# A change to a kernel

A Trainium2 kernel in raw Bass. Each change is traced through the code before it is run; then its result is given, and at the end why.

## The inputs

From the reference program:

~~~python
D_MODEL = 1024
BATCH = 1
SEQ = 256
DEPTH = 2
DEC_BATCH = 8
DEC_SEQ = 1
PAST_LEN = 1024
PAGE_SIZE = 128
GM_GROUPS = 4
GM_GROUP_DIM = D_MODEL // 16
W_A = GM_GROUPS * GM_GROUP_DIM
GM_CHUNK = 128
MLA_HEADS = 4
MLA_NOPE = 64
MLA_ROPE = 32
MLA_V = 64
MLA_Q_RANK = D_MODEL // 4
MLA_KV_RANK = D_MODEL // 8
W_B = MLA_HEADS * MLA_V
MLA_SCALE = (MLA_NOPE + MLA_ROPE) ** -0.5
ROPE_THETA = 10000.0
Q_BLOCK = 128
GDN_HEADS = 4
GDN_DK = 64
GDN_DV = 64
W_C = GDN_HEADS * GDN_DV
QKV_DIM = GDN_HEADS * (2 * GDN_DK + GDN_DV)
CONV_W = 4
GDN_CHUNK = 64
MEM_TOKENS = 256
MEM_HEADS = 4
MEM_DIM = 64
W_M = MEM_HEADS * MEM_DIM
N_BRANCH = 4
BR_WIDTH = 256
N_GROUPS = 4
EXPERTS_PER_GROUP = 8
N_EXPERTS = N_GROUPS * EXPERTS_PER_GROUP
TOP_K = 2
D_EXPERT = D_MODEL // 4
EPS = 1e-6
IN_SPLITS = (2 * W_A, MLA_Q_RANK, MLA_KV_RANK, MLA_ROPE, QKV_DIM, W_C, GDN_HEADS, GDN_HEADS, W_M, N_BRANCH * D_MODEL)
IN_DIM = sum(IN_SPLITS)
~~~

The reference program's inputs, by name, type and shape:

~~~text
x_prompt: float32 [1, 256, 1024]
mem_prompt: float32 [1, 256, 1024]
x_sample: float32 [8, 1, 1024]
cache_mla_ckv: float32 [2, 80, 128, 128]
cache_mla_kr: float32 [2, 80, 128, 32]
cache_mem_k: float32 [2, 8, 256, 4, 64]
cache_mem_v: float32 [2, 8, 256, 4, 64]
state_gdn: float32 [2, 8, 4, 64, 64]
state_conv: float32 [2, 8, 3, 768]
page_table: int32 [8, 8]
norm1_g: float32 [2, 1024]
w_in: float32 [2, 1024, 6312]
gm_norm_g: float32 [2, 256]
gm_ws: float32 [2, 4, 128, 128]
gm_b: float32 [2, 4, 128]
mla_cq_g: float32 [2, 256]
mla_w_uq: float32 [2, 256, 4, 96]
mla_qn_g: float32 [2, 64]
mla_qr_g: float32 [2, 32]
mla_ckv_g: float32 [2, 128]
mla_kr_g: float32 [2, 32]
mla_w_uk: float32 [2, 128, 4, 64]
mla_kn_g: float32 [2, 64]
mla_w_uv: float32 [2, 128, 4, 64]
gdn_conv_w: float32 [2, 4, 768]
gdn_a_log: float32 [2, 4]
gdn_dt_bias: float32 [2, 4]
gdn_out_g: float32 [2, 64]
mem_norm_g: float32 [2, 1024]
mem_w_kv: float32 [2, 1024, 512]
mem_qn_g: float32 [2, 64]
mem_kn_g: float32 [2, 64]
w_branch: float32 [2, 4, 256, 1024]
w_out: float32 [2, 1024, 1024]
norm2_g: float32 [2, 1024]
moe_wg: float32 [2, 1024, 4]
moe_bg: float32 [2, 4]
moe_we: float32 [2, 1024, 32]
moe_be: float32 [2, 32]
moe_w_gate: float32 [2, 32, 1024, 256]
moe_w_up: float32 [2, 32, 1024, 256]
moe_w_down: float32 [2, 32, 256, 1024]
~~~

## The kernel

This version passes the check below. Parts that the changes do not touch are left out, as marked.

~~~python
from contextlib import ExitStack
import numpy as np
import concourse.bass as bass
from concourse import mybir
F32 = mybir.dt.float32
F32R = mybir.dt.float32r
I32 = mybir.dt.int32
U32 = mybir.dt.uint32
ALU = mybir.AluOpType
ACT = mybir.ActivationFunctionType
AX = mybir.AxisListType
P = 128
# ... lines 13 to 92 left out
HOME, LOADS = plan()
# ... lines 94 to 251 left out
def project(nc, A, E, l, F):
# ... lines 253 to 255 left out
    with E["Phase"]("proj") as ph:
        S = ph.sem
# ... lines 258 to 275 left out
        def _(sp):
            if l == 0:
# ... lines 278 to 280 left out
                for i in range(2):
                    ks = slice(half * i, half * i + half)
                    sp.dma_start(xT[:, ks], A["xT"][:, ks]).then_inc(S(f"x{i}_loaded"), 16)
            sp.dma_start(wtm[:], A["w_tm"][l]).then_inc(S("wtm_loaded"), 16)
            sp.dma_start(E["vec"][:], A["vec"][l]).then_inc(S("vec_loaded"), 16)
            for i in range(2):
                sp.dma_start(wfm[i][:], A["w_fm"][l, i]).then_inc(S(f"wfm{i}_loaded"), 16)
# ... lines 288 to 295 left out
            with sp.Fori(1, FM_N // 2) as t:
                for i in range(2):
                    tile = A["w_fm"][l, 2 * t + i]
                    sp.wait_ge(S(f"w{i}_split"), t)
                    sp.dma_start(wfm[i][:], tile).then_inc(S(f"wfm{i}_loaded"), 16)
            for i in range(2):
                gate_load(sp, S, A, l, F, i, i)
            for i in range(2):
                sp.wait_ge(S(f"gw{i}_loaded"), 16)
# ... lines 305 to 309 left out
        def _(dve):
# ... lines 311 to 316 left out
            for i in range(2):
                ks = slice(half * i, half * i + half)
                if l == 0:
                    dve.wait_ge(S(f"x{i}_loaded"), 16)
# ... lines 321 to 344 left out
            def split(t):
                for i in range(2):
                    if not isinstance(t, int) or t > 0:
                        dve.wait_ge(S(f"fm{i}_done"), t)
                    dve.wait_ge(S(f"wfm{i}_loaded"), 16 * t + 16)
# ... lines 350 to 480 left out
def gate_load(sp, S, A, l, F, slot, tile, used=None):
# ... lines 482 to 484 left out
    sp.dma_start(F["wf"][slot][:], src).then_inc(S(f"gw{slot}_loaded"), 16)
def gate_multiply(pe, S, E, F, slot, loads, to, copied=None):
    if not isinstance(loads, int) or loads:
        pe.wait_ge(S(f"gw{slot}_loaded"), 16 * loads)
# ... lines 489 to 502 left out
        S = ph.sem
# ... lines 504 to 775 left out
        S = ph.sem
# ... lines 777 to 1024 left out
def mla_decode(nc, A, E, l, B, F):
# ... lines 1026 to 1031 left out
    with E["Phase"]("mlad") as ph:
        S = ph.sem
# ... lines 1034 to 1068 left out
        def _(sp):
# ... lines 1070 to 1075 left out
            for i in range(2):
                sp.wait_ge(S(f"gw{i}_loaded"), 32)
# ... lines 1078 to 1236 left out
def gdn(nc, A, E, l, F):
# ... lines 1238 to 1240 left out
    with E["Phase"]("gdn") as ph:
        S = ph.sem
# ... lines 1243 to 1277 left out
        def _(sp):
# ... lines 1279 to 1295 left out
            for i in range(2):
                sp.wait_ge(S(f"gw{i}_loaded"), 4 * GDN_TILES)
            sp.wait_ge(S("stored"), 80)
        @ph.b.tensor
        def _(pe):
# ... lines 1301 to 1333 left out
            def fill(n, into):
                for _ in range(n):
                    r, k = filled["tile"], filled["k"]
                    if k == 0:
                        pe.wait_ge(S(f"gw{r % 4}_loaded"), 16 * (r // 4 + (r % 4 >= 2)))
# ... lines 1339 to 1623 left out
                 "gs_ready")
            step(v.tensor_copy(gs[:, :, 3 * HD], gb[0:N, 0, 2, :]), "gs_ready")
            step(v.tensor_copy(gs[:, :, 3 * HD + 1], e1[0:N, 1, 2, :]), "gs_ready")
            qv, kvec, beta, eg = rs[:, 0:HD], rs[:, HD:2 * HD], rs[:, 3 * HD:3 * HD + 1], rs[:, 3 * HD + 1:GS]
            wide = [P, 16, HD]
            def decode_values():
                dve.wait_ge(S("rs_done"), 1)
                step(v.tensor_copy(rs[:], bank[5][:, RS:RS + GS]))
                step(tt(v16[:], rs[:, 2 * HD:3 * HD].rearrange("p (a b) -> p a b", a=4),
                        C("mv").unsqueeze(2).to_broadcast([P, 4, 16]), ALU.mult))
                step(red(oX[:, 0, :], v16[:].rearrange("p a b -> p b a"), AX.X, ALU.add))
                dve.wait_ge(S("state_loaded"), 16)
                step(tt(pr[:], st[:], kvec.unsqueeze(1).to_broadcast(wide), ALU.mult))
            def decode_new_value():
                step(red(v16[:, 1, :], pr[:], AX.X, ALU.add))
                step(ts(v16[:, 0, :], v16[:, 0, :], eg, beta, ALU.mult, ALU.mult))
                step(stt(v16[:, 2, :], oX[:, 0, :], beta, v16[:, 0, :], ALU.mult, ALU.subtract))
            def decode_output():
                step(tt(pr[:, 0, :], qv, kvec, ALU.mult))
                step(red(sc1[:, 0:1], pr[:, 0, :], AX.X, ALU.add))
                step(ts(v16[:, 1, :], v16[:, 1, :], eg, None, ALU.mult))
                step(stt(v16[:, 3, :], v16[:, 2, :], sc1[:, 0:1], v16[:, 1, :], ALU.mult, ALU.add))
                step(tt(oX[:], C("m16").unsqueeze(2).to_broadcast([P, 16, 16]),
                        v16[:, 3, :].unsqueeze(1).to_broadcast([P, 16, 16]), ALU.mult), "oX_ready")
            for j in range(2):
                dve.wait_ge(S("kv_ready"), j + 1)
                step(tt(Rr[:, j], kv[:, j, 256:512].rearrange("p (h e) -> p h e", h=H),
                        gb[:, 0, j].unsqueeze(2).to_broadcast([P, H, HD]), ALU.mult))
                if j:
                    step(tt(pr[:], st[:], qv.unsqueeze(1).to_broadcast(wide), ALU.mult))
                dve.wait_ge(S("kS_done"), j + 1)
                for par in range(2):
                    w = wG[:, 1, j].rearrange("p (a b) -> p b a", b=2)[:, par].unsqueeze(2).to_broadcast([P, 2, HD])
                    step(tt(by_parity(u[:, 1], par), bank[par][:, 0:P].rearrange("p (a e) -> p a e", a=2), w,
                            ALU.mult))
                step(tt(Rr[:, j], Rr[:, j], u[:, 1], ALU.subtract), "R_ready", wait=False)
                decode_new_value() if j else decode_values()
                dve.wait_ge(S("u_done"), j + 1)
                u4 = bank[2][:, 0:H * HD].rearrange("p (h e) -> p h e", h=H)
                step(v.tensor_copy(u[:, 0], u4), "u_ready", wait=False)
                step(tt(u[:, 1], u4, wG[:, 2, j].unsqueeze(2).to_broadcast([P, H, HD]), ALU.mult), "u_ready",
                     wait=False)
                if j:
                    decode_output()
                else:
                    step(red(v16[:, 0, :], pr[:], AX.X, ALU.add))
                dve.wait_ge(S("o_done"), j + 1)
                for par in range(2):
                    o = HD * par
                    p4 = bank[3 + par][o:o + HD, 0:256].rearrange("p (a t) -> p a t", a=2)
                    step(v.tensor_copy(oT[o:o + HD, :, P * j:P * j + P], p4))
                    step(tt(oT[o:o + HD, :, P * j:P * j + P], oT[o:o + HD, :, P * j:P * j + P],
                            bank[5][o:o + HD, 0:256].rearrange("p (a t) -> p a t", a=2), ALU.add), "o_read")
                dve.wait_ge(S("ku_done"), j + 1)
                for h in range(H):
                    o, a = HD * (h % 2), h // 2
                    step(stt(ST[o:o + HD, a, :], ST[o:o + HD, a, :], EG[o:o + HD, j, h, P - 1:P],
                             bank[2][o:o + HD, KU + HD * a:KU + HD * a + HD], ALU.mult, ALU.add), "state_ready")
            dve.wait_ge(S("os_done"), 1)
            step(v.tensor_copy(oT[:, :, NP_TOK:T], bank[0][:, OS:OS + 2 * N].rearrange("p (t n) -> p t n", t=2)))
            step(tt(osq[:], oT[:], oT[:], ALU.mult), "osq_ready")
            step(stt(oT[:], oT[:], V("gdn_g"), zg[:], ALU.mult, ALU.mult))
def mix(nc, A, E, l, F):
    xT, brT, bank = (E[k] for k in ("xT", "brT", "bank"))
    g0, gT = F["g0"], F["gT"]
    with E["Phase"]("mix") as ph:
        S = ph.sem
        w = F["wbr"]
        wo = [ph.sb(f"wo{i}", [P, KT, P]) for i in range(4)]
        mixT = ph.sb("mixT", [P, KT, T])
        wrt = ph.sb("wrt", [P, KT, 36])
        warm = ph.sb("warm", [P, 1])
        identr = ph.sb("identr", [P, P], F32R)
        sq = [ph.sb(f"sq{i}", [P, T]) for i in range(2)]
        parts = [[ph.sb(f"part{i}{s}", [P, T], F32R) for s in range(2)] for i in range(2)]
        xTM = E["xTM"]
        def gates(dt, b, n):
            first = 4 * dt + b
            if isinstance(dt, int):
                return (g0 if first < MLA_TILES else gT)[:, first % MLA_TILES:first % MLA_TILES + n, :]
# ... lines 1704 to 1712 stand in the diff
                    sp.wait_ge(S(f"p{s}_done"), 4 * i)
                    sp.dma_start(w[s][:], src).then_inc(S(f"w{s}_loaded"), 16)
            def piece(v, j, slot, release):
                at = slice(TILE // 2 * (j % 2), TILE // 2 * (j % 2) + TILE // 2)
# ... lines 1717 to 1729 stand in the diff
            def pair(i):
                for s in range(2):
                    if not isinstance(i, int):
                        pe.wait_ge(S(f"w{s}_loaded"), 16 * i)
                        pe.wait_ge(S(f"p{s}_read"), 4 * i)
                    for b in range(4):
                        for k in range(2):
                            mm = pe.matmul(bank[4 * s + b][:, 0:T], w[s][:, 2 * b + k, :], brT[:, 2 * b + k, :],
                                           start=k == 0, stop=k == 1)
                        mm.then_inc(S(f"p{s}_done"), 1)
            pair(0)
            with pe.Fori(1, KT // 2) as i:
                pair(i)
            def follow(k):
                pe.wait_ge(S("sq_ready"), k + 1)
                for c, (t0, n) in enumerate(CHUNKS):
                    mm = pe.matmul(bank[RT_SQUARES + c][0:n, 0:1], sq[k % 2][:, t0:t0 + n], E["ones"][:, 0:1],
                                   start=k == 0, stop=k == KT - 1)
                mm.then_inc(S("ss_done"), 1)
                pe.matmul(bank[RT_LOGITS][0:36, 0:T], wrt[:, k, :], xT[:, k, :], start=k == 0, stop=k == KT - 1)
                for part in range(2):
                    pe.wait_ge(S("split_ready"), 2 * k + part + 1)
                    if k:
                        pe.wait_ge(S(f"part{part}_copied"), 2 * k)
                    for c, (t0, n) in enumerate(CHUNKS):
                        mm = pe.transpose(bank[2 + part][0:n, P * c:P * c + P].bitcast(F32R),
                                          parts[part][k % 2][:, t0:t0 + n], identr[:])
                    mm.then_inc(S(f"part{part}_turned"), 1)
            pe.wait_ge(S("mix_ready"), KT)
            pe.wait_ge(S("wrt_ready"), 1)
            pe.wait_ge(S("identr_ready"), 1)
            for dt in range(KT):
                i = dt % 4
                pe.wait_ge(S(f"wo{i}_loaded"), 16 * (dt // 4) + 16)
                if dt >= 2:
                    pe.wait_ge(S("x_ready"), dt - 1)
                for k in range(KT):
                    mm = pe.matmul(bank[dt % 2][:, 0:T], wo[i][:, k, :], mixT[:, k, :], start=k == 0, stop=k == KT - 1)
                mm.then_inc(S("o_done"), 1)
                if dt:
                    follow(dt - 1)
            follow(KT - 1)
        @ph.b.scalar
        def _(act):
            def sigmoid(dt):
                nc.scalar.activation(gates(dt, 0, 4), gates(dt, 0, 4), ACT.Sigmoid).then_inc(S("gates_ready"), 1)
            sigmoid(0)
            sigmoid(1)
            with act.Fori(2, KT) as dt:
                sigmoid(dt)
            nc.scalar.activation(warm[:], E["epsc"][:], ACT.Sqrt).then_inc(S("root_here"), 1)
            act.wait_ge(S("tail_set"), 1)
            for k in range(KT):
                at = slice(P * k, P * k + P)
                for part in range(2):
                    act.wait_ge(S(f"part{part}_turned"), k + 1)
                    nc.scalar.copy(xTM[:, 2 * part:2 * part + 2, at],
                                   bank[2 + part][:, 0:2 * P].rearrange("p (c d) -> p c d", c=2))\
                        .then_inc(S(f"part{part}_copied"), 1)
                    nc.scalar.copy(xTM[32 * part:32 * part + NS_TOK, 4, at], bank[2 + part][0:NS_TOK, 2 * P:3 * P])\
                        .then_inc(S(f"part{part}_copied"), 1)
        @ph.b.vector
        def _(dve):
            tt = nc.vector.tensor_tensor
            def pair(i):
                for s in range(2):
                    dt = 2 * i + s
                    dve.wait_ge(S("gates_ready"), dt + 1)
                    for b in range(4):
                        g = gates(dt, b, 1).squeeze(1)
                        dve.wait_ge(S(f"p{s}_done"), 4 * i + b + 1)
                        tt(g, g, bank[4 * s + b][:, 0:T], ALU.mult).then_inc(S(f"p{s}_read"), 1)
                    dve.wait_ge(S(f"p{s}_read"), 4 * i + 4)
                    lo, hi = gates(dt, 0, 2), gates(dt, 2, 2)
                    tt(lo, lo, hi, ALU.add).then_inc(S("halved"), 1)
                    dve.wait_ge(S("halved"), dt + 1)
                    a, b = (gates(dt, x, 1).squeeze(1) for x in range(2))
                    out = mixT[:, dt, :] if isinstance(dt, int) else mixT[:, bass.ds(dt, 1), :].squeeze(1)
                    tt(out, a, b, ALU.add).then_inc(S("mix_ready"), 1)
            pair(0)
            nc.vector.memset(xTM[:, 4, :].bitcast(F32), 0.0).then_inc(S("tail_set"), 1)
            nc.vector.tensor_copy(identr[:], E["C"]("ident")).then_inc(S("identr_ready"), 1)
            dve.wait_ge(S("wrt_loaded"), 16)
            tt(wrt[:], wrt[:], E["V"]("g2", 0, KT).unsqueeze(2).to_broadcast([P, KT, 36]), ALU.mult)\
# ... lines 1814 to 1853 left out
        mla(nc, A, E, l, dict(F, gT=g0, at=0, spare=reused[:, z + 2 * w:], **rows))
# ... lines 1855 to 1861 left out
    gdn(nc, A, E, l, dict(F, at=DECODE_TILES))
    memory(nc, A, E, l, dict(F, at=DECODE_TILES + GDN_TILES))
# ... lines 1864 to 1874 left out
def moe(nc, A, E, l):
# ... lines 1876 to 1881 left out
    with E["Phase"]("moe") as ph:
        S = ph.sem
# ... lines 1884 to 1936 left out
        def _(sp):
# ... lines 1938 to 1943 left out
            for v, j, slot, release in [LOADS[4], *LOADS[8:]]:
# ... lines 1945 to 1952 left out
                for g in range(4):
                    if kind == "base":
                        into, src = ring[slot][g], A["w_x"][l, 4 * b + g, i][:, at]
                        sp.dma_start(into, src).then_inc(S(f"w{slot}_loaded"), 16)
                    else:
                        e, used = held[g]
                        sp.dma_start(ring[slot][g][:], A["w_x"][l, e, i][:, at], cond=used)\
                            .then_inc(S(f"w{slot}_loaded"), 16)
# ... lines 1961 to 1966 left out
        def _(pe):
# ... lines 1968 to 2013 left out
            def weights_here(v, j):
                slot, use = HOME[v, j]
                if use > (slot in IN_MIX):
                    pe.wait_ge(S(f"w{slot}_loaded"), 64 * (use - (slot in IN_MIX)))
# ... lines 2018 to 2334 left out
def arrange(I):
# ... lines 2336 to 2348 left out
    return {
# ... lines 2350 to 2382 left out
        "w_out": f(I["w_out"].reshape(L, KT, P, KT, P).transpose(0, 3, 2, 1, 4)),
        "w_rt": f(np.concatenate([I["moe_wg"], I["moe_we"]], -1).reshape(L, KT, P, 36).transpose(0, 2, 1, 3)),
# ... lines 2385 to 2404 left out
    A = {n: nc.dram_tensor("in_" + n, a.shape, mybir.dt.from_np(a.dtype), kind="ExternalInput").ap()
         for n, a in arrays.items()}
    for n, shape in OUTS.items():
        A[n] = nc.dram_tensor(n, shape, F32, kind="ExternalOutput").ap()
    build(nc, A)
    return restore(run_bass_kernel_spmd(nc, [{"in_" + n: a for n, a in arrays.items()}], core_ids=[0]).results[0])
~~~

## The check

Each version is built for the chip and then run in the instruction-level simulator with its race detector on. The run must end, and the outputs must be finite and agree with the reference within bounds. A version can fail by a data race, a semaphore race, a deadlock, NaN or inf, wrong values, a read of memory that it has not written, or a refusal by the build. The simulator fills memory that was never written with NaN and refuses most reads of bytes that still belong to an earlier tile.

## Change 1, to the kernel above

~~~diff
--- before.py
+++ after.py
@@ -1704,9 +1704,6 @@
             return gT[:, bass.ds(first - MLA_TILES, n), :]
         @ph.b.sync
         def _(sp):
-            for i in range(4):
-                sp.dma_start(wo[i][:], A["w_out"][l, i]).then_inc(S(f"wo{i}_loaded"), 16)
-            sp.dma_start(wrt[:], A["w_rt"][l]).then_inc(S("wrt_loaded"), 16)
             with sp.Fori(1, KT // 2) as i:
                 for s in range(2):
                     src = A["w_br"][l, 2 * i + s]
@@ -1717,13 +1714,16 @@
                 for g in range(4):
                     sp.dma_start(E["ring"][slot][g][:], A["w_x"][l, 4 * ORDER[v][1] + g, j // 2][:, at])\
                         .then_inc(S("early_loaded"), 16)
+            for i in range(4):
+                sp.dma_start(wo[i][:], A["w_out"][l, i]).then_inc(S(f"wo{i}_loaded"), 16)
+            sp.dma_start(wrt[:], A["w_rt"][l]).then_inc(S("wrt_loaded"), 16)
             for n in range(4):
                 piece(*LOADS[n])
             for i in range(4):
                 sp.wait_ge(S("o_done"), i + 1)
                 sp.dma_start(wo[i][:], A["w_out"][l, 4 + i]).then_inc(S(f"wo{i}_loaded"), 16)
-                if i < 3:
-                    piece(*LOADS[5 + i])
+                if i:
+                    piece(*LOADS[4 + i])
             sp.wait_ge(S("early_loaded"), 64 * len(IN_MIX))
         @ph.b.tensor
         def _(pe):
~~~

### Trace

1. The hunks, in order.
   - Hunk 1 removes from the head of the sync body the four first loads of `wo[i]` (`wo{i}_loaded` to 16) and the load of `wrt` (`wrt_loaded` to 16). The `Fori(1, KT // 2)` that reloads `w[s]` now comes first.
   - Hunk 2 puts the same five loads after that loop and after the `def piece`, before `for n in range(4): piece(*LOADS[n])`.
   - Hunk 3 changes `if i < 3: piece(*LOADS[5 + i])` into `if i: piece(*LOADS[4 + i])`, touching `E["ring"]` and `early_loaded`.

2. Constants: D_MODEL = 1024 and P = 128. `wo` is `[P, KT, P]` and `w_out` is reshaped to `(L, KT, P, KT, P)`, so KT = 8. The sync loop runs i = 1, 2, 3, each with s = 0, 1.

3. Sync loop waits: `sp.wait_ge(S(f"p{s}_done"), 4 * i)` asks for 4, 8 and 12. The increments come from PE's `pair`, one per b, four per s and trip. So i = 1 needs PE `pair(0)`, i = 2 needs PE `pair(1)`, and i = 3 needs PE `pair(2)`. A sync instruction behind the loop is issued only when all of those have been met.

4. PE waits: `pair(0)` has an integer argument and skips both waits, so p0_done and p1_done reach 4. `pair(1)` waits for `w{s}_loaded` 16 and `p{s}_read` 4. `pair(2)` waits for `w{s}_loaded` 32 and `p{s}_read` 8. Who raises `p{s}_read` to 8?

5. The only printed increment of `p{s}_read` is DVE's `tt(g, g, bank[4 * s + b][:, 0:T], ALU.mult).then_inc(S(f"p{s}_read"), 1)`, inside DVE's `pair`. `pair(0)` gives 4 to each. Value 8 needs DVE `pair(1)`.

6. DVE program order is `pair(0)`, the memset of `xTM[:, 4, :]`, the copy into `identr`, then `dve.wait_ge(S("wrt_loaded"), 16)`, then the scaling of `wrt`. No other call of `pair` stands between `def pair` and that wait. The calls for later pairs are in lines left out, but those lines follow the scaling. `mix_ready` must reach KT = 8 for PE and `pair(0)` gives 2, so the later pairs exist and lie behind the wait for `wrt_loaded`.

7. Who raises `wrt_loaded`? Only `sp.dma_start(wrt[:], ...)`, now behind the sync loop. By hand:
   - Sync i = 1: p0_done and p1_done are 4 after PE `pair(0)`. Both w slots are loaded, w0_loaded and w1_loaded go to 16.
   - PE `pair(1)`: w loads 16, reads 4 from DVE `pair(0)`. It runs, and p0_done and p1_done become 8.
   - Sync i = 2: 8 is met, and w0_loaded and w1_loaded go to 32.
   - PE `pair(2)`, s = 0: w0_loaded is 32, but p0_read is 4 and 8 is asked. PE stops.
   - Sync i = 3, s = 0: p0_done is 8 and 12 is asked. Sync stops before the `wrt` load.
   - DVE: `pair(0)` is finished, and it stops at `wrt_loaded` 16 with the value at 0.

8. Can anything break the ring? The scalar engine's sigmoids give `gates_ready` without waits, and afterwards it needs `tail_set` and `part0_turned`, so it raises neither `p0_read` nor `wrt_loaded`. The overview in the Trainium skill says that each engine has its own instruction stream and synchronizes through semaphores, so a sync wait holds back every load behind it on that queue. The cycle is DVE on sync (`wrt_loaded`), sync on PE (`p0_done` 12), PE on DVE (`p0_read` 8). Before the change the `wrt` load was issued ahead of the loop and this ring was open.

9. Hunk 3, had it been reached: before, i = 0, 1, 2 issued LOADS[5], [6], [7]; now i = 1, 2, 3 issue LOADS[5], [6], [7]. The set of pieces and the total of `early_loaded` are unchanged, and each comes one `o_done` later, so a piece's release is met no sooner. The `piece` wait on `release` stands in lines not fully printed; LOADS[4] stays in `moe` as `[LOADS[4], *LOADS[8:]]`. No fault shows here.

10. The moved `wo` loads: the first PE reader waits `wo{i}_loaded` 16, and the reload waits `o_done` i + 1 after them, so order and counts hold. With these waits in place, later issue by itself makes no race.

11. Weighing: the ring of step 7 does not depend on DMA timing or on engine speed, since each value is capped by program order. It is met in layer 0's mix phase. Nothing earlier in the kernel changes. The forecast is a deadlock with sync at `p0_done` 12, PE at `p0_read` 8 and DVE at `wrt_loaded` 16.

Verdict before the run: it deadlocks (chance of passing: 2 in 100).

### Result

The version deadlocked.

~~~text
DeadlockException: Deadlock detected!
simulate(): machine quiescent with 50 timeline(s) still parked — deadlock:
  core 0 I-15875: parked on SemWait { wait: SyncWait { sync_type: semaphore, id: 110, ant_name: Some("mix_p0_done"), wait_mode: sem_ge_reg, wait_value: None, wait_reg: Some("SP_tmp_3342") }, receive_overhead_ns: 0 }
  core 0 I-3433: parked on SemWait { wait: SyncWait { sync_type: semaphore, id: 121, ant_name: Some("mix_p0_read"), wait_mode: sem_ge_reg, wait_value: None, wait_reg: Some("PE_tmp_3430") }, receive_overhead_ns: 29 }
  core 0 I-3679: parked on SemWait { wait: SyncWait { sync_type: semaphore, id: 129, ant_name: Some("mix_part0_turned"), wait_mode: sem_ge_imm, wait_value: Some(1), wait_reg: None }, receive_overhead_ns: 8 }
[cut]
~~~

## Trying a fix

Step 7 found this fault: the printed part of the message, cut after three entries, parks SP on `mix_p0_done` and PE on `mix_p0_read`. A repair can issue the `wrt` load before the sync loop; the `wo` loads are outside the ring and stay moved.

~~~diff
--- before.py
+++ after.py
@@ -1705,4 +1705,5 @@
         @ph.b.sync
         def _(sp):
+            sp.dma_start(wrt[:], A["w_rt"][l]).then_inc(S("wrt_loaded"), 16)
             with sp.Fori(1, KT // 2) as i:
                 for s in range(2):
@@ -1717,5 +1718,4 @@
             for i in range(4):
                 sp.dma_start(wo[i][:], A["w_out"][l, i]).then_inc(S(f"wo{i}_loaded"), 16)
-            sp.dma_start(wrt[:], A["w_rt"][l]).then_inc(S("wrt_loaded"), 16)
             for n in range(4):
                 piece(*LOADS[n])
~~~

With `wrt` issued first, DVE passes `wrt_loaded` and can reach its later pairs, which raise `p0_read` for PE and so let sync finish its loop. The first `wo` loads are needed only after `mix_ready` reaches KT, which does not depend on them. Counts and space are unchanged. The remaining risk is a `release` wait in a left-out line of `piece`, but the pieces keep their order and come no earlier, so a pass is likely. Chance of passing: 94 in 100.

The patched version passed the check.

The run confirms that the order of the `wrt` load alone closed the ring and that the late `wo` loads and the shifted pieces pass with it; the patched version was not run on a chip. The patch cures the fault and adds no wait. It gives up only the later issue of `wrt`. The late `wo` loads and the shift of the pieces were not tested apart from each other. The risk named before the run does not exist: `piece` in `mix` is printed whole, its last lines in the diff, and it never waits on its argument `release`.

## Why change 1 failed

The rule is that a load behind a wait on an issuing queue cannot start until the wait is met, so it must not be what the wait's own increments depend on. It follows from the Trainium skill's overview page, which gives each engine its own instruction stream joined only by semaphores. Before the change the `wrt` load stood ahead of every wait of the sync body. The ring lies in program order and semaphore counts, so a chip would hang too (not run).

The trace in hindsight. Steps 5 to 7 decided it, and their values hold when recounted: 4, 8 and 12 for sync, 16 and 32 for the w loads, 8 for `p0_read` in PE `pair(2)`. The labels in step 1 are off: the printed diff has two hunks, and step 1 counts the second one as hunks 2 and 3. Step 6 placed the later DVE pairs in left-out lines, inferred from `mix_ready` reaching KT; the deadlock and the repair agree with that. The patched version keeps the shift of the pieces and the late `wo` loads, and its pass agrees in the simulator with step 10 and with step 9's finding of no fault. Step 9 is wrong that a wait on `release` stands in lines of `piece` not fully printed: the body is the `at` line of the kernel text and the `for g in range(4)` load at the head of the second hunk, with no wait in it. The pieces are held back only by the waits that stand ahead of them in the sync body.

To carry over. When a load is moved down a DMA-issuing queue past a semaphore wait, in a loop or not, find the waits on that load and check whether an engine must pass one of them before the increments that the queue's wait needs can be given, by that engine itself or by another that waits on it. In a loop, check every trip.
